# A change to a kernel

A Trainium2 kernel in raw Bass. Each change is traced through the code before it is run; then its result is given, and at the end why.

## The inputs

From the reference program:

~~~python
D_MODEL = 1024
BATCH = 1
SEQ = 512
DEPTH = 2
DEC_BATCH = 8
DEC_SEQ = 8
PAST_LEN = 512
PAGE_SIZE = 128
N_MIXERS = 2
N_NSA_LAYERS = (DEPTH + 1) // 2
N_GDN_LAYERS = DEPTH // 2
NSA_HEAD_DIM = 64
NSA_HEADS = D_MODEL // NSA_HEAD_DIM
NSA_KV_GROUPS = 4
NSA_Q_WIDTH = NSA_HEADS * NSA_HEAD_DIM
NSA_KV_WIDTH = NSA_KV_GROUPS * NSA_HEAD_DIM
NSA_N_KV = 6
NSA_CACHED = 4
NSA_IN = NSA_Q_WIDTH + NSA_N_KV * NSA_KV_WIDTH + 3 * NSA_HEADS
CMP_BLOCK = 32
CMP_STRIDE = 16
SEL_BLOCK = 64
SEL_TOP_N = 8
WINDOW = 512
NSA_Q_BLOCK = 64
FORCE_BONUS = 1e4
REL_BUCKETS = 32
REL_MAX_DIST = 128
GDN_HEAD_K = 128
GDN_HEAD_V = 128
GDN_QK_HEADS = D_MODEL // GDN_HEAD_K
GDN_V_HEADS = 2 * GDN_QK_HEADS
GDN_QK_W = GDN_QK_HEADS * GDN_HEAD_K
GDN_V_W = GDN_V_HEADS * GDN_HEAD_V
GDN_CONV = 4
GDN_CONV_CH = 2 * GDN_QK_W + GDN_V_W
GDN_IN = GDN_CONV_CH + GDN_V_W + 2 * GDN_V_HEADS
GDN_CHUNK = 64
FFN_HIDDEN = 4 * D_MODEL
RMS_EPS = 1e-6
NEG_INF = -1e30
~~~

The reference program's inputs, by name, type and shape:

~~~text
x_prompt: float32 [1, 512, 1024]
x_sample: float32 [8, 8, 1024]
cache_kv: float32 [1, 40, 128, 4, 4, 64]
cache_win: float32 [1, 8, 512, 2, 4, 64]
state_ssm: float32 [1, 8, 16, 128, 128]
state_conv: float32 [1, 8, 3, 4096]
page_table: int32 [8, 4]
rel_bias: float32 [32, 16]
norm_mix: float32 [2, 1024]
norm_ffn: float32 [2, 1024]
norm_final: float32 [1024]
nsa_w_in: float32 [1, 1024, 2608]
nsa_w_out: float32 [1, 1024, 1024]
nsa_cmp_w1: float32 [1, 2, 32, 64, 64]
nsa_cmp_w2: float32 [1, 2, 64, 64]
nsa_cmp_pe: float32 [1, 2, 32, 64]
gdn_w_in: float32 [1, 1024, 6176]
gdn_conv_w: float32 [1, 4, 4096]
gdn_a_log: float32 [1, 16]
gdn_dt_bias: float32 [1, 16]
gdn_norm_w: float32 [1, 128]
gdn_w_out: float32 [1, 2048, 1024]
ffn_w1: float32 [2, 1024, 4096]
ffn_w2: float32 [2, 4096, 1024]
~~~

## The kernel

This version passes the check below. Parts that the changes do not touch are left out, as marked.

~~~python
from contextlib import ExitStack
import numpy as np
import concourse.bass as bass
from concourse import mybir
F32 = mybir.dt.float32
I32 = mybir.dt.int32
ALU = mybir.AluOpType
ACT = mybir.ActivationFunctionType
AX = mybir.AxisListType.X
D = 1024
KD = D // 128
TP = 512
# ... lines 13 to 27 left out
SLOTS = 4
# ... lines 29 to 86 left out
def release_semaphores(S, keep=()):
    kept = S.dense[keep].semaphores() if keep else []
    gone = [s for s in S.held if not any(s is k for k in kept)]
    S.nc.clear_and_free_semaphores(gone)
    S.nc.all_engine_barrier(sem_only=True)
    S.held = kept
def keep_busy(S, times, bank, at=0):
    n = (512 - at) // 32
    for _ in range(times):
        S.nc.tensor.matmul(S.ps[:, bank, at:at + 32 * n], S.ones[:], S.ones[:, 0:32].unsqueeze(1).broadcast_to([128, n, 32]),
                           start=True, stop=True, skip_group_check=True)
class Dense:
    def __init__(self, S, name, weights, kslots):
        self.weights = S.dram[weights]
        self.kslots, self.groups = kslots, self.weights.shape[0] // kslots
        self.prefetched = False
        self.units = kslots * self.groups
        self.loaded = [S.sem(f"{name}_w{i}_loaded") for i in range(SLOTS)]
        self.product = S.sem(f"{name}_product")
        self.bank_free = S.sem(f"{name}_bank_free")
        self.wait_step = S.sem(f"{name}_sp_step")
# ... lines 108 to 111 left out
class DenseStages(dict):
    def __init__(self, S, kslots):
        self.S, self.kslots = S, kslots
# ... lines 115 to 120 left out
def dense_prefetch(sp, S, nxt, prev=None):
    for u in range(SLOTS):
        if prev is not None:
            v = prev.units - SLOTS + (u - prev.units) % SLOTS
            sp.wait_ge(prev.product, 2 * (v // prev.kslots + 1))
        sp.dma_start(S.ring[:, u], nxt.weights[u]).then_inc(nxt.loaded[u], 16)
    nxt.prefetched = True
def dense_loads(sp, S, d):
# ... lines 129 to 142 left out
    if iters > 1:
        per = 2 * d.body_groups()
        with sp.Fori(1, iters) as it:
            for v in range(body):
                prev = v - SLOTS
# ... lines 148 to 151 left out
def dense_products(pe, S, d, moving, scaled=None, between=None):
# ... lines 153 to 155 left out
    def group(it, g):
        for ks in range(d.kslots):
# ... lines 158 to 164 left out
            for m in range(2):
# ... lines 166 to 168 left out
                for k in range(KD):
# ... lines 170 to 173 left out
                    first, last = ks == 0 and k == 0, ks == d.kslots - 1 and k == KD - 1
# ... lines 175 to 183 left out
        for it in range(iters):
# ... lines 185 to 195 left out
def dense_chunks(eng, S, d, emit, after=None, ready=None):
# ... lines 197 to 199 left out
    if after is None:
        eng.sem_inc(d.bank_free, 4)
    if ready is not None:
        eng.wait_ge(*ready)
    def body(it, groups):
        for g in range(groups):
            for m in range(2):
                eng.wait_ge(made, it * (2 * gb) + 2 * g + m + 1 + base)
# ... lines 208 to 219 left out
class Norm:
    def __init__(self, S, name, index):
        self.index = index
        self.squared = S.sem(f"{name}_squared")
        self.summed = S.sem(f"{name}_summed")
        self.mean = S.sem(f"{name}_mean")
        self.root = S.sem(f"{name}_root")
        self.scaled = S.sem(f"{name}_scaled")
def norm_scalar(act, S, n, arrived=None):
    for k in range(KD):
        if arrived is not None:
            act.wait_ge(arrived[k], 16)
        S.nc.scalar.activation(S.xn[:, k], S.x[:, k], ACT.Square).then_inc(n.squared, 1)
# ... lines 233 to 241 left out
def norm_vector(dve, S, n, between=None):
    v = S.nc.vector
    dve.wait_ge(n.summed, 1)
    v.tensor_scalar(S.rstd[:, 1].rearrange("p (h t) -> p h t", h=2), S.pairs[:, 0], 1.0 / D, EPS, ALU.mult, ALU.add).then_inc(n.mean, 1)
# ... lines 246 to 253 left out
class Setup:
    def __init__(self, S, sb):
        self.table, self.line = sb("table", [64, 16]), sb("line", [16, LREV])
        self.line_sel = sb("line_sel", [64, LREV])
        self.ones_set, self.table_set, self.table_zero = S.sem("ones_set"), S.sem("table_set"), S.sem("table_zero")
        self.x_in = [S.sem(f"x{k}_in") for k in range(KD)]
        self.norm_in, self.line_in, self.const_in = S.sem("norm_in"), S.sem("line_in"), S.sem("const_in")
        self.line_mm, self.line_sb = S.sem("line_mm"), S.sem("line_sb")
        self.line_out, self.bias_in = S.sem("line_out"), S.sem("bias_in")
        S.pages_in = S.sem("pages_in")
        self.squared, self.added, self.summed = S.sem("x_squared"), S.sem("x_added"), S.sem("x_summed")
        self.weighted = S.sem("x_weighted")
        self.mean, self.root, self.rstd = S.sem("x_mean"), S.sem("x_root"), S.sem("x_rstd")
# ... lines 267 to 322 left out
def setup_vector(dve, S, u, bank_free):
    v = S.nc.vector
    dve.wait_ge(u.norm_in, 16)
    for k in range(KD):
        dve.wait_ge(u.x_in[k], 16)
        v.tensor_scalar(S.xn[:, k], S.x[:, k], S.normw[:, k:k + 1], None, ALU.mult).then_inc(u.weighted, 1)
# ... lines 329 to 342 left out
def nsa_in_stage(S):
# ... lines 344 to 358 left out
    prompt_in, product, bias_set = sem("cmp_prompt_in"), sem("cmp_product"), sem("cmp_bias_set")
    other_half, added, silu_done = sem("cmp_other_half"), sem("cmp_added"), sem("cmp_silu_done")
    second_mm, stored = sem("cmp_second_mm"), sem("cmp_stored")
    with ExitStack() as ctx:
# ... lines 363 to 384 left out
        block = ctx.enter_context(nc.Block(no_gpsimd_drain=True))
# ... lines 386 to 592 left out
def prompt_attention_stage(S):
    nc = S.nc
    NJ = PT * 4
    with ExitStack() as ctx:
# ... lines 597 to 619 left out
        S.keys_in, S.rows_in, S.blocks_in = ([sem(f"da_{k}_in{b}") for b in range(KV_BUFFERS)] for k in ("keys", "rows", "blocks"))
        block = ctx.enter_context(nc.Block(no_gpsimd_drain=True))
# ... lines 622 to 812 left out
        def _(dve):
# ... lines 814 to 891 left out
            def out_copy(m):
                dve.wait_ge(pv, 2 * m + 2)
                dve.wait_ge(cpv, m + 1)
                v.tensor_copy(S.xn[:, m, 0:TP], S.ps[:, OB + m % 2, :]).then_inc(o_out, 1)
# ... lines 896 to 924 left out
def decode_attention_stage(S):
    nc = S.nc
    WINDOWS = [(0, 1), (1, 1), (0, 0), (1, 0)] + [(n, br) for n in range(2, NSEQ) for br in (1, 0)]
    NW = len(WINDOWS)
    last = {n: max(w for w in range(NW) if WINDOWS[w][0] == n) for n in range(NSEQ)}
    with ExitStack() as ctx:
        sb = lambda name, shape: ctx.enter_context(nc.sbuf_tensor(name, shape, F32))
# ... lines 932 to 957 left out
        block = ctx.enter_context(nc.Block(no_gpsimd_drain=True))
        out_d = S.dense["nsa_out"]
        @block.sync
        def _(sp):
            for n in range(1, NSEQ):
                if n >= KV_BUFFERS:
                    sp.wait_ge(pv, last[n - KV_BUFFERS] + 1)
                kv_load(sp, S, n)
            sp.wait_ge(pv, last[4] + 1)
            sp.dma_start(S.x[:].rearrange("p k t -> p (k t)"), S.x_dram[:]).then_inc(x_back, 16)
            for n, slots in ((5, (2, 3)), (6, (0, 1))):
                sp.wait_ge(pv, last[n] + 1)
# ... lines 970 to 974 left out
        def _(pool):
# ... lines 976 to 990 left out
            def selection(n):
                if n >= 2:
                    pool.wait_ge(cached, WINDOWS.index((n - 2, 0)) + 1)
# ... lines 994 to 1006 left out
        def _(pe):
# ... lines 1008 to 1094 left out
            for w in range(2, NW + 5):
# ... lines 1096 to 1103 left out
                for n in range(NSEQ):
                    if last[n] + 4 == w:
# ... lines 1106 to 1108 left out
        def _(act):
# ... lines 1110 to 1127 left out
            def out_copy(n):
                act.wait_ge(o_turned, n + 1)
                for half in range(2):
                    p = slice(64 * half, 64 * half + 64)
                    a_.activation(
                        S.xn[p, :, n * TD + TP:n * TD + TP + TD].rearrange("p (k h) t -> p k h t", k=2),
# ... lines 1134 to 1140 left out
            for w in range(2, NW + 5):
# ... lines 1142 to 1145 left out
                for n in range(NSEQ):
                    if last[n] + 4 == w:
                        out_copy(n)
        @block.vector
        def _(dve):
# ... lines 1151 to 1171 left out
            def combine(n):
                bank = S.ps[:, OB + n % 2, :]
                dve.wait_ge(pv, last[n] + 1)
# ... lines 1175 to 1225 left out
            for w in range(2, NW + 4):
                if w < NW:
                    scores(w)
                for n in range(NSEQ):
                    if last[n] + 3 == w:
# ... lines 1231 to 1238 left out
class Seven:
    def __init__(self, S, name):
        self.weights = S.dram["w_" + name]
        self.units = self.weights.shape[0]
        self.prefetched = False
        self.loaded = [S.sem(f"{name}_w{i}_loaded") for i in range(SLOTS)]
        self.product = S.sem(f"{name}_product")
    def semaphores(self):
        return [*self.loaded, self.product]
class Block7:
    def __init__(self, kind, part, index, units):
        self.kind, self.part, self.index, self.units = kind, part, index, units
def mlp_blocks():
    blocks, u = [], 0
    for part in range(2):
        for i in range(8):
            blocks.append(Block7("up", part, i, [u]))
            u += 1
        for i in range(4):
            blocks.append(Block7("down", part, i, [u, u + 1]))
            u += 2
    return blocks
ON_VECTOR = 6
class Final:
    STARTS, WIDTHS = (0, 128, 256, 384, 448), (128, 128, 128, 64, 128)
    def __init__(self, S, x_sum, prod):
        sums = x_sum[:].rearrange("p a b t -> p (a b t)").rearrange("p (k t) -> p k t", t=T)
        self.sq = [sums[:, k] for k in range(6)] + [prod[:, 0, k] for k in range(2)]
        self.diag = prod[:, 1].rearrange("p a t -> p (a t)")[:, 0:640].rearrange("p (c t) -> p c t", c=5)
        self.columns = lambda kind: S.rstd[:, 1, 5 * kind:5 * kind + 5]
        flat = S.ps[:].rearrange("p b c -> p (b c)")
        self.sum = lambda c: flat[:, 384 * c:384 * c + 1]
        self.sums = flat[:, 0:1920].rearrange("p (c t) -> p c t", c=5)[:, :, 0]
        self.rows = S.pairs[:, 1]
        sem = lambda name: S.sem(f"final_{name}")
        self.squared, self.added, self.weighted = sem("squared"), sem("added"), sem("weighted")
        self.summed, self.mean, self.root, self.rstd = sem("summed"), sem("mean"), sem("root"), sem("rstd")
        self.diagonal, self.spread, self.copied = sem("diagonal"), sem("spread"), sem("copied")
        self.halves = sem("halves")
        self.scaled, self.scaled_last, self.out = sem("scaled"), sem("scaled_last"), sem("y_out")
def final_weight(S, k):
    return S.normw[:, 4 * KD + k:4 * KD + k + 1]
def final_squares(act, S, f, pair, done):
    act.wait_ge(*done)
    for k in (2 * pair, 2 * pair + 1):
        S.nc.scalar.activation(f.sq[k], S.x[:, k], ACT.Square).then_inc(f.squared, 1)
        S.nc.scalar.activation(S.xn[:, k], S.x[:, k], ACT.Copy, scale=final_weight(S, k)).then_inc(f.weighted, 1)
# ... lines 1286 to 1293 left out
def final_scalar(act, S, f, c21, c12):
    a_ = S.nc.scalar
    act.wait_ge(c21, 24)
    a_.activation(f.sq[7], S.x[:, 7], ACT.Square).then_inc(f.squared, 1)
    a_.activation(f.sq[6][:, 0:HT], S.x[:, 6, 0:HT], ACT.Square).then_inc(f.squared, 1)
    a_.activation(S.xn[:, 7], S.x[:, 7], ACT.Copy, scale=final_weight(S, 7)).then_inc(f.weighted, 1)
    a_.activation(S.xn[:, 6, 0:HT], S.x[:, 6, 0:HT], ACT.Copy, scale=final_weight(S, 6)).then_inc(f.weighted, 1)
    act.wait_ge(c12, 24)
    a_.activation(f.sq[6][:, HT:T], S.x[:, 6, HT:T], ACT.Square).then_inc(f.squared, 1)
    a_.activation(S.xn[:, 6, HT:T], S.x[:, 6, HT:T], ACT.Copy, scale=final_weight(S, 6)).then_inc(f.weighted, 1)
# ... lines 1304 to 1307 left out
    for k in range(ON_VECTOR, KD):
        act.wait_ge(f.scaled_last, k - ON_VECTOR + 1)
        act.dma_start(S.out["y"][:, k, :], S.xn[:, k]).then_inc(f.out, 16)
def final_tensor(pe, S, f, c12):
    nc = S.nc
    pe.wait_ge(c12, 23)
# ... lines 1314 to 1335 left out
def final_vector(dve, S, f):
# ... lines 1337 to 1349 left out
    for k in range(ON_VECTOR):
        v.tensor_tensor(S.xn[:, k], S.xn[:, k], S.rstd[:, 0], ALU.mult).then_inc(f.scaled, 1)
def final_gpsimd(pool, S, f):
# ... lines 1353 to 1357 left out
    for k in range(ON_VECTOR, KD):
        S.nc.gpsimd.tensor_tensor(S.xn[:, k], S.xn[:, k], S.rstd[:, 0], ALU.mult).then_inc(f.scaled_last, 1)
def final_stores(sp, S, f):
    for k in range(ON_VECTOR):
# ... lines 1362 to 1368 stand in the diff
    blocks = mlp_blocks()
    ups = [n for n, k in enumerate(blocks) if k.kind == "up"]
    downs = [n for n, k in enumerate(blocks) if k.kind == "down"]
    up_no, down_no = {n: i for i, n in enumerate(ups)}, {n: i for i, n in enumerate(downs)}
    last_block = {u: n for n, k in enumerate(blocks) for u in k.units}
    ups_to = lambda n: sum(1 for m in ups if m <= n)
    downs_to = lambda n: sum(1 for m in downs if m <= n)
    with ExitStack() as ctx:
        sb = lambda name, shape: ctx.enter_context(nc.sbuf_tensor(f"{name}{layer}", shape, F32))
# ... lines 1378 to 1382 left out
        xq = S.xn[:].rearrange("p (a m) (h t) -> p a (m h) t", m=2, h=2)
# ... lines 1384 to 1386 left out
        squared, sq_added, mean_mm, mean, root, rstd = (sem(k) for k in ("squared", "sq_added", "mean_mm", "mean", "root", "rstd"))
        w_summed, p1_read, u2_set, u3_set = sem("w_summed"), sem("p1_read"), sem("u2_set"), sem("u3_set")
        c11_up, c11_down, c22, c21, c12 = sem("c11_up"), sem("c11_down"), sem("c22"), sem("c21"), sem("c12")
# ... lines 1390 to 1396 stand in the diff
                     5: wsum[:, slot, 0], 6: wsum[:, slot, 1], 3: wsum[:, slot, 2]}[p]
            return where[:, 128 * k:128 * k + 128]
        def moving(kind, p, pair):
# ... lines 1400 to 1406 left out
        def _(sp):
# ... lines 1408 to 1412 left out
            if nxt is not None:
                for u in range(SLOTS):
                    sp.wait_ge(d.product, 7 * (last_block[d.units - SLOTS + u] + 1))
                    sp.dma_start(S.ring[:, u], nxt.weights[u]).then_inc(nxt.loaded[u], 16)
                nxt.prefetched = True
# ... lines 1418 to 1420 left out
        def _(pe):
            for n, blk in enumerate(blocks):
                base = 4 * (n % 2)
                for unit in blk.units:
                    pe.wait_ge(d.loaded[unit % SLOTS], 16 * (unit // SLOTS + 1))
                pairs = 4 * len(blk.units)
                opening = blk.kind == "down" and blk.index == 0
                for p, begin, end in FIRST_DOWN_RUNS if opening else [(p, 0, pairs) for p in PRODUCTS]:
                    if n >= 2 and begin == 0:
                        if p == 1 and up_no.get(n - 2) is not None:
                            pe.wait_ge(c11_up, ups_to(n - 2))
                        elif p == 1:
                            pe.wait_ge(c11_down, downs_to(n - 2))
                        elif p == 5:
                            pe.wait_ge(c12, n - 1)
                        elif p == 6:
                            pe.wait_ge(u3_set, n - 1)
                        elif p == 4:
                            pe.wait_ge(c21, n - 1)
# ... lines 1440 to 1443 left out
                    elif p == 3:
                        pe.wait_ge(c22, n + 1)
                    if p in SUMMED:
                        pe.wait_ge(w_summed, 4 * blk.units[-1] + SUMMED[p])
                    if n == 0 and p in (1, 5):
                        keep_busy(S, 2, 4, HT)
                    if n == 0 and p in X_SUMMED:
                        pe.wait_ge(x_summed, X_SUMMED[p])
                    if n == 0 and p == 2:
                        pe.wait_ge(weighted_odd, 4)
                    if n == 1 and p == 6:
                        pe.wait_ge(mean, 2)
                    for pair in range(begin, end):
                        if n == 0 and p == 1:
                            pe.wait_ge(weighted, pair + 1)
                        if blk.kind == "down" and blk.index == 0:
                            pe.wait_ge(hidden, 5 * (8 * blk.part + pair) + HIDDEN[p])
                        mm = nc.tensor.matmul(S.ps[:, base + BANK[p], 0:HT], stationary(p, blk.units[pair // 4], pair % 4),
                                              moving(blk.kind, p, pair), start=pair == 0 and p in OPENS,
                                              stop=pair == pairs - 1, skip_group_check=True)
                    if end == pairs:
                        mm.then_inc(d.product, 1)
                if n == 0:
                    pe.wait_ge(sq_added, KD - 1)
                    for half in range(2):
                        mm = nc.tensor.matmul(S.ps[:, 5 + 2 * half, 0:HT], S.ones[:], sq[:, 0, half * HT:half * HT + HT],
                                              start=True, stop=True)
                    mm.then_inc(mean_mm, 1)
            if final:
                final_tensor(pe, S, final, c12)
            else:
                pe.wait_ge(c11_down, len(downs) - 1)
                keep_busy(S, 2, 0)
        @block.scalar
        def _(act):
            for k in range(1, KD, 2):
                nc.scalar.activation(S.xn[:, k], S.x[:, k], ACT.Copy,
                                     scale=S.normw[:, index * KD + k:index * KD + k + 1]).then_inc(weighted_odd, 1)
            for k in range(KD):
                nc.scalar.activation(sq[:, k], S.x[:, k], ACT.Square).then_inc(squared, 1)
            for n, blk in enumerate(blocks):
                base = 4 * (n % 2)
                if n == 1:
# ... lines 1487 to 1489 left out
                if n >= 2:
                    act.wait_ge(u3_set, n - 1)
# ... lines 1492 to 1498 left out
                if final and n > tail:
                    act.wait_ge(hidden, 5 * len(ups))
                    final_squares(act, S, final, n - tail - 1, (c12, n))
            if final:
                final_scalar(act, S, final, c21, c12)
        @block.gpsimd
        def _(pool):
            g = nc.gpsimd
            def sum_weights(unit):
# ... lines 1508 to 1510 left out
                g.tensor_tensor(quad[:, slot, 2], quad[:, slot, 0], quad[:, slot, 2], ALU.subtract).then_inc(w_summed, 1)
                pool.wait_ge(w_summed, 4 * unit + 1)
                g.tensor_tensor(wsum[:, slot, 1], wsum[:, slot, 0], quad[:, slot, 0], ALU.subtract).then_inc(w_summed, 1)
                pool.wait_ge(w_summed, 4 * unit + 3)
                g.tensor_tensor(wsum[:, slot, 2], quad[:, slot, 1], wsum[:, slot, 1], ALU.subtract).then_inc(w_summed, 1)
            sum_weights(0)
            for k in range(1, KD):
                pool.wait_ge(squared, k + 1)
                if k > 1:
                    pool.wait_ge(sq_added, k - 1)
                g.tensor_tensor(sq[:, 0], sq[:, 0], sq[:, k], ALU.add).then_inc(sq_added, 1)
            for n, blk in enumerate(blocks):
                if n + 1 < len(blocks):
                    for unit in blocks[n + 1].units:
# ... lines 1525 to 1527 left out
                if blk.kind == "up":
# ... lines 1529 to 1531 left out
                    pool.wait_ge(c12, n + 1)
# ... lines 1533 to 1535 left out
                else:
                    i, m = down_no[n], 2 * blk.index
# ... lines 1538 to 1540 left out
                    pool.wait_ge(u3_set, n + 1)
                    pool.wait_ge(c22, n + 1)
                    x2 = S.x[:, m + 1].rearrange("p (h t) -> p h t", h=2)
                    g.tensor_tensor(x2, x2, u3[:, n % 2:n % 2 + 1, :].broadcast_to([128, 2, HT]), ALU.add).then_inc(x_added, 1)
            if final:
                final_gpsimd(pool, S, final)
        @block.vector
        def _(dve):
            v = nc.vector
            for k in range(0, KD, 2):
                v.tensor_scalar(S.xn[:, k], S.x[:, k], S.normw[:, index * KD + k:index * KD + k + 1], None,
                                ALU.mult).then_inc(weighted, 1)
            dve.wait_ge(weighted, 4)
            v.tensor_tensor(x_sum[:, 0], xq[:, :, 1], xq[:, :, 0], ALU.subtract).then_inc(x_summed, 1)
            dve.wait_ge(weighted_odd, 4)
            dve.wait_ge(x_summed, 1)
            v.tensor_tensor(x_sum[:, 1], xq[:, :, 3], x_sum[:, 0], ALU.subtract).then_inc(x_summed, 1)
            v.tensor_tensor(xq[:, :, 1], xq[:, :, 3], xq[:, :, 1], ALU.subtract).then_inc(x_summed, 1)
            dve.wait_ge(x_summed, 2)
# ... lines 1560 to 1575 left out
            for n, blk in enumerate(blocks):
                a, b, c, e = (S.ps[:, 4 * (n % 2) + k, 0:HT] for k in range(4))
                up = blk.kind == "up"
                steps = STEP if up or blk.index else FIRST_DOWN_STEP
                after = lambda p: dve.wait_ge(d.product, 7 * n + steps[p])
                i = up_no[n] if up else down_no[n]
                m = 2 * blk.index
                if not up:
                    after(5)
                    x22 = S.x[:, m + 1, HT:T]
                    v.tensor_tensor(x22, x22, c, ALU.add).then_inc(c22, 1)
# ... lines 1587 to 1599 left out
                v.tensor_tensor(u3[:, n % 2], p1[:, n % 2], b, ALU.add).then_inc(u3_set, 1)
                if up:
                    dve.wait_ge(u3_set, n + 1)
                    v.tensor_tensor(prod[:, i % 2, 1, HT:T], u3[:, n % 2], c, ALU.add).then_inc(c22, 1)
                    after(4)
                    v.tensor_tensor(prod[:, i % 2, 1, 0:HT], u3[:, n % 2], e, ALU.add).then_inc(c21, 1)
# ... lines 1606 to 1609 left out
                    v.tensor_tensor(prod[:, i % 2, 0, HT:T], u2[:, n % 2], c, ALU.add).then_inc(c12, 1)
# ... lines 1611 to 1618 left out
                else:
# ... lines 1620 to 1622 left out
                    v.tensor_tensor(x21, x21, e, ALU.add).then_inc(c21, 1)
                    if final and n == len(blocks) - 1:
                        final_half(dve, S, final)
                    after(3)
                    x12 = S.x[:, m, HT:T]
                    v.tensor_tensor(x12, x12, c, ALU.add).then_inc(c12, 1)
# ... lines 1629 to 1635 stand in the diff
    per = pairs // 4
    blocks = [range(per * i, per * i + per) for i in range(4)]
    block_of = lambda unit: unit // per
    with ExitStack() as ctx:
        sb = lambda k, shape: ctx.enter_context(nc.sbuf_tensor(f"{name}_{k}", shape, F32))
        last_sum = sb("last_sum", [128, pairs, HT])
        first_sums = sb("first_sums", [128, 2, pairs, HT])[:] if room is None else room
        sums = [first_sums[:, 0], first_sums[:, 1], last_sum[:]]
        wsum = sb("wsum", [128, SLOTS, 3, 512])
        p1, u2, u3 = sb("p1", [128, 2, HT]), sb("u2", [128, 2, HT]), sb("u3", [128, 2, HT])
        quad = S.ring[:].rearrange("p s (q c) -> p s q c", q=4)
        by_pair = [a.rearrange("p (g e) t -> p g e t", g=q.shape[1]) for a in sums]
# ... lines 1648 to 1654 stand in the diff
                     5: wsum[:, slot, 0], 6: wsum[:, slot, 1], 3: wsum[:, slot, 2]}[p]
            return where[:, 128 * k:128 * k + 128]
# ... lines 1657 to 1663 left out
        def _(sp):
            if not d.prefetched:
                dense_prefetch(sp, S, d)
            if back is not None:
                sp.wait_ge(*back)
# ... lines 1669 to 1672 left out
            for u in range(SLOTS):
                sp.wait_ge(d.product, 7 * (block_of(d.units - SLOTS + u) + 1))
                sp.dma_start(S.ring[:, u], nxt.weights[u]).then_inc(nxt.loaded[u], 16)
            nxt.prefetched = True
        @block.tensor
        def _(pe):
            for n, units in enumerate(blocks):
# ... lines 1680 to 1682 left out
                for p in order(n):
                    if n >= 2:
                        if p == 1:
                            pe.wait_ge(c11, n - 1)
                        elif p == 5:
                            pe.wait_ge(c12, n - 1)
                        elif p == 6:
                            pe.wait_ge(u3_set, n - 1)
                        elif p == 4:
                            pe.wait_ge(c21, n - 1)
# ... lines 1693 to 1696 left out
                    elif p == 3:
                        pe.wait_ge(c22, n + 1)
# ... lines 1699 to 1702 left out
                    for pair in range(pairs):
                        mm = nc.tensor.matmul(S.ps[:, base + BANK[p], 0:HT], stationary(p, units[pair // 4], pair % 4),
                                              moving(p, pair), start=pair == 0 and p in OPENS, stop=pair == pairs - 1,
                                              skip_group_check=True)
                    mm.then_inc(d.product, 1)
            pe.wait_ge(c11, 3)
            keep_busy(S, 2, 0)
        @block.scalar
        def _(act):
            for n in range(4):
                act.wait_ge(d.product, 7 * n + 1)
                if n >= 2:
                    act.wait_ge(u3_set, n - 1)
                nc.scalar.activation(p1[:, n % 2], S.ps[:, 4 * (n % 2), 0:HT], ACT.Copy).then_inc(p1_read, 1)
        @block.gpsimd
        def _(pool):
            g = nc.gpsimd
            def sum_weights(n):
                slots = [unit % SLOTS for unit in blocks[n]]
                for unit in blocks[n]:
# ... lines 1723 to 1737 left out
            if back is not None:
                pool.wait_ge(x_back, 16)
            for n in range(4):
# ... lines 1741 to 1745 left out
                pool.wait_ge(u3_set, n + 1)
                pool.wait_ge(c22, n + 1)
# ... lines 1748 to 1750 left out
        def _(dve):
# ... lines 1752 to 1758 left out
            if back is not None:
                dve.wait_ge(x_back, 16)
            for n in range(4):
                a, b, c, e = (S.ps[:, 4 * (n % 2) + k, 0:HT] for k in range(4))
                after = lambda p: dve.wait_ge(d.product, 7 * n + order(n).index(p) + 1)
# ... lines 1764 to 1766 left out
                v.tensor_tensor(x22, x22, c, ALU.add).then_inc(c22, 1)
# ... lines 1768 to 1774 left out
                v.tensor_tensor(x11, x11, a, ALU.add).then_inc(c11, 1)
                after(7)
                v.tensor_tensor(u3[:, n % 2], p1[:, n % 2], b, ALU.add).then_inc(u3_set, 1)
# ... lines 1778 to 1780 left out
                v.tensor_tensor(x21, x21, e, ALU.add).then_inc(c21, 1)
                after(3)
                x12 = S.x[:, m, HT:T]
                v.tensor_tensor(x12, x12, c, ALU.add).then_inc(c12, 1)
            dve.wait_ge(c12, 4)
def gdn_in_stage(S):
    nc = S.nc
    d = S.dense["gdn_in"]
    z = S.dense["gdn_z"]
    sem = lambda name: S.sem(f"gi_{name}")
# ... lines 1791 to 1798 left out
    with ExitStack() as ctx:
        sb = lambda name, shape: ctx.enter_context(nc.sbuf_tensor(f"gi_{name}", shape, F32))
# ... lines 1801 to 1818 left out
        xq = S.xn[:].rearrange("p (a m) (h t) -> p a (m h) t", m=2, h=2)
# ... lines 1820 to 1825 left out
        u2_set, u3_set, c11, c22, c21, c12 = (sem(k) for k in ("u2_set", "u3_set", "c11", "c22", "c21", "c12"))
# ... lines 1827 to 1833 left out
        block = ctx.enter_context(nc.Block(no_gpsimd_drain=True))
# ... lines 1835 to 1849 left out
        def _(sp):
# ... lines 1851 to 1859 left out
            def conv_out(hg, first, last, blocks_done):
                sp.wait_ge(last_set, 2 * blocks_done)
                rows, at = S.out["conv"][hg][:, first:last], slice(8 * hg + first, 8 * hg + last)
# ... lines 1863 to 1885 left out
        def _(pe):
            def after_block(n):
                b, e_ = (S.ps[:, 4 * ((n + 1) % 2) + k, :] for k in (1, 3))
                if n >= 1:
                    pe.wait_ge(u3_set, min(n, NB))
                    pe.wait_ge(c21, min(n, NB))
# ... lines 1892 to 1897 left out
                if n == GATE_MM:
                    pe.wait_ge(loaded, 96)
                    for out, half in halves_of:
                        for k in range(KD):
                            mm = nc.tensor.matmul(out[0:2 * GV, 0:HT], abw[:, k, :], S.xn[:, k, half * HT:half * HT + HT],
# ... lines 1903 to 1950 left out
            for n in range(NB):
                base = 4 * (n % 2)
                pe.wait_ge(d.loaded[n % SLOTS], 16 * (n // SLOTS + 1))
                for p in PRODUCTS:
                    if n >= 2:
                        if p == 1:
                            pe.wait_ge(c11, n - 1)
                        elif p == 5:
                            pe.wait_ge(c12, n - 1)
                        elif p == 6:
                            pe.wait_ge(u3_set, n - 1)
                        elif p == 4:
                            pe.wait_ge(c21, n - 1)
# ... lines 1964 to 1986 left out
            pe.wait_ge(u3_set, NB)
            pe.wait_ge(c21, NB)
            unit_sums(14)
            pe.wait_ge(c11, NB - 1)
            pe.wait_ge(c12, NB - 1)
            unit_sums(15)
            pe.wait_ge(c12, NB)
            keep_busy(S, 8, 6)
        @block.scalar
        def _(act):
            a_ = nc.scalar
            for k in range(1, KD, 2):
                a_.activation(S.xn[:, k], S.x[:, k], ACT.Copy, scale=S.normw[:, 2 * KD + k:2 * KD + k + 1]).then_inc(weighted_odd, 1)
# ... lines 2000 to 2015 left out
            def unit_square(e):
# ... lines 2017 to 2025 left out
                n, m = ORDER.index((c // 8, c % 8 // 2)), c % 2
# ... lines 2027 to 2035 left out
            for n in range(NB + 4):
# ... lines 2037 to 2044 left out
                if n < NB:
                    act.wait_ge(d.product, 7 * n + STEP[1])
                    if n:
                        act.wait_ge(u3_set, n)
# ... lines 2049 to 2060 left out
                if n < NB:
                    act.wait_ge(d.product, 7 * n + STEP[5])
                    if n:
                        act.wait_ge(c22, n)
# ... lines 2065 to 2087 left out
                if n < NB:
# ... lines 2089 to 2091 left out
                    a_.activation(prod[:, 0, 0:HT], S.ps[:, base, 0:HT], ACT.Copy).then_inc(c11, 1)
# ... lines 2093 to 2100 left out
        def _(pool):
# ... lines 2102 to 2114 left out
            def normalise(n):
# ... lines 2116 to 2131 left out
                pool.wait_ge(c11, n + 1)
                pool.wait_ge(c12, n + 1)
# ... lines 2134 to 2158 left out
            for k in range(4):
                g.tensor_tensor(S.xn[:, k], S.xn[:, k], S.rstd[:, 1], ALU.mult).then_inc(xn_scaled, 1)
        @block.vector
        def _(dve):
            v = nc.vector
            for k in range(0, KD, 2):
                v.tensor_scalar(S.xn[:, k], S.x[:, k], S.normw[:, 2 * KD + k:2 * KD + k + 1], None, ALU.mult).then_inc(weighted, 1)
# ... lines 2166 to 2199 left out
            for n in range(NB + 4):
# ... lines 2201 to 2246 left out
                if n < NB:
                    dve.wait_ge(p1_read, n + 1)
                    dve.wait_ge(p6_read, n + 1)
                    if n:
                        dve.wait_ge(c12, n)
# ... lines 2252 to 2254 left out
                if n < NB:
                    after(7)
                    if n:
                        dve.wait_ge(c21, n)
                    v.tensor_tensor(u3[:], p1[:], b, ALU.add).then_inc(u3_set, 1)
                    dve.wait_ge(u3_set, n + 1)
# ... lines 2261 to 2263 left out
                    v.tensor_tensor(prod[:, 1, HT:T], u3[:], p5[:], ALU.add).then_inc(c22, 1)
                    after(4)
                    v.tensor_tensor(prod[:, 1, 0:HT], u3[:], e_, ALU.add).then_inc(c21, 1)
                    after(3)
                    dve.wait_ge(u2_set, n + 1)
                    v.tensor_tensor(prod[:, 0, HT:T], u2[:], c, ALU.add).then_inc(c12, 1)
# ... lines 2270 to 2284 left out
class Counted:
    def __init__(self, S, name, steps):
        self.order = {e: {step: i + 1 for i, step in enumerate(names)} for e, names in steps.items()}
        self.sem = {e: S.sem(f"{name}_{e}") for e in steps}
# ... lines 2289 to 2302 left out
def wait_step(eng, c, e, job, step=None):
    n = len(c.order[e])
    k = 0 if step is None else c.order[e][step]
    eng.wait_ge(c.sem[e], job * n + (n + k))
# ... lines 2307 to 2316 left out
def gdn_stage(S):
    nc = S.nc
    zd, out_d = S.dense["gdn_z"], S.dense["gdn_out"]
    with ExitStack() as ctx:
# ... lines 2321 to 2339 left out
        NQ = Counted(S, "gdn_norm_seq", NORM_STEPS)
# ... lines 2341 to 2344 left out
        S.seq_stored = (seq_out, 64)
# ... lines 2346 to 2348 left out
        block = ctx.enter_context(nc.Block(no_gpsimd_drain=True))
# ... lines 2350 to 2369 left out
        def _(sp):
            for hg in range(4):
# ... lines 2372 to 2376 left out
                for u in (2 * hg, 2 * hg + 1):
# ... lines 2378 to 2380 left out
                    nxt = zd if u + SLOTS < 8 else out_d
                    unit = u + SLOTS if u + SLOTS < 8 else u - SLOTS
                    sp.dma_start(S.ring[:, u % SLOTS], nxt.weights[unit]).then_inc(nxt.loaded[u % SLOTS], 16)
# ... lines 2384 to 2388 left out
        def _(pool):
            g = nc.gpsimd
            def g_rows(c, b, i, job, hg, pr):
                rows = rows_of(c)
                prev, pj = before(b, hg, pr)
                wait_step(pool, prev, "pe", pj, "value" if prev is Q else "kcum")
# ... lines 2395 to 2398 left out
            def pairs(c, b, job):
# ... lines 2400 to 2444 left out
            for c in (*C, Q):
                pool.sem_inc(c.sem["pool"], len(c.order["pool"]))
# ... lines 2447 to 2449 left out
            for hg in range(4):
                qkv = S.gq[:, 8 * hg:8 * hg + 8]
                for pr in range(3):
# ... lines 2453 to 2461 left out
                    if hg == 0 and pr < 2:
                        for k in range(4 + 2 * pr, 6 + 2 * pr):
                            g.tensor_tensor(S.xn[:, k], S.xn[:, k], S.rstd[:, 1], ALU.mult).then_inc(xn_ready, 1)
# ... lines 2465 to 2477 left out
        def _(pe):
            ident = S.c("ident")
            def tile_products(c, b, i, job, hg, pr, qkv):
# ... lines 2481 to 2483 left out
                prev, pj = before(b, hg, pr)
                if pr:
                    wait_step(pe, prev, "vec", pj, "u")
# ... lines 2487 to 2495 left out
                if pr:
                    wait_step(pe, prev, "vec", pj, "state3")
# ... lines 2498 to 2504 left out
            def tile_front(c, b, i, job, hg, pr, qkv):
                rows, blocks = rows_of(c), blocks_of(c)
# ... lines 2507 to 2511 left out
                prev, pj = before(b, hg, pr)
# ... lines 2513 to 2516 left out
                wait_step(pe, prev, "act", pj, "kcum")
# ... lines 2518 to 2630 left out
            for c in (*C, Q, *N, NQ):
                pe.sem_inc(c.sem["pe"], len(c.order["pe"]))
            pe.sem_inc(zm_used, 2)
            pe.sem_inc(ue_used, 2)
            def z_products(hg):
                for c in range(4):
                    n = 4 * hg + c
                    unit, pair = n // 2, 3 - c % 2
                    for k in range(KD):
# ... lines 2640 to 2649 left out
                        for half in range(2):
                            mm = nc.tensor.matmul(S.pairs[:, pair, half, :],
                                                  S.ring[:, unit % SLOTS, k * 256 + (c % 2) * 128:k * 256 + (c % 2) * 128 + 128],
                                                  S.xn[:, k, half * HT:half * HT + HT], start=k == 0, stop=k == KD - 1)
# ... lines 2654 to 2732 left out
        def _(act):
            a_ = nc.scalar
            def tile_front(c, b, i, job, hg, pr):
                rows = rows_of(c)
                B, w = buf[b], 4 * rows
                prev, pj = before(b, hg, pr)
                wait_step(act, c, "pe", job, "vturn")
                wait_step(act, prev, "pe", pj, "value")
# ... lines 2741 to 2745 left out
                wait_step(act, prev, "pe", pj, "out")
# ... lines 2747 to 2792 left out
            for c in (*C, Q, *N, NQ):
                act.sem_inc(c.sem["act"], len(c.order["act"]))
            def silu_z(hg, c):
# ... lines 2796 to 2801 left out
                a_.activation(halves(zs[:, c]), S.pairs[:, 3 - c % 2], ACT.Silu).then_inc(z_out, 1)
# ... lines 2803 to 2841 left out
        def _(dve):
            v = nc.vector
            def pair_weights(c, b, i, job, hg, pr):
                rows = rows_of(c)
                prev, pj = before(b, hg, pr)
                wait_step(dve, c, "pe", job, "kk")
                wait_step(dve, prev, "pe", pj)
# ... lines 2849 to 2854 left out
            def front(c, b, i, job, hg, pr):
                rows = rows_of(c)
                B = buf[b]
                prev, pj = before(b, hg, pr)
                wait_step(dve, c, "act", job, "decay")
                wait_step(dve, c, "pe", job, "kk")
                wait_step(dve, prev, "pe", pj, "value")
# ... lines 2862 to 2865 left out
            def query_key(c, b, job, hg, pr):
                rows = rows_of(c)
                pairs = lambda x: x.rearrange("p (a e t) -> p a e t", a=2, e=2)
                prev, pj = before(b, hg, pr)
                if prev is not Q:
                    wait_step(dve, prev, "pe", pj, "out")
# ... lines 2872 to 2874 left out
                done(v.tensor_tensor(pairs(flat(B_(b, "qk"), rows)), qk, pairs(flat(B_(b, "u"), rows)), ALU.mult), c, "vec")
# ... lines 2876 to 2937 left out
            for c in (*C, Q, *N, NQ):
                dve.sem_inc(c.sem["vec"], len(c.order["vec"]))
            for hg in range(4):
                for pr in range(3):
# ... lines 2942 to 2962 left out
                    if (hg, pr) in LATE_AT:
                        unit_length(16 - LATE + LATE_AT.index((hg, pr)))
# ... lines 2965 to 2983 left out
                last = norm_sum(NQ, 0, 3) if hg == 3 else iter(())
                for _ in range(2):
                    next(last, None)
                for j in range(4):
# ... lines 2988 to 2990 left out
                    for h in range(2):
                        dve.wait_ge(seq_mm, hg * 8 + 2 * j + h + 1)
                        part = seq_state[:, j, 4 * h:4 * h + 4, :]
                        v.tensor_tensor(part, part, S.ps[:, 2 * h, :].rearrange("p (n v) -> p n v", n=4),
# ... lines 2995 to 3004 stand in the diff
    with ExitStack() as ctx:
        S.held = []
        S.sem = lambda name: new_semaphore(S, name)
        sb = lambda name, shape, dt=F32: ctx.enter_context(nc.sbuf_tensor(name, shape, dt))
        S.ps = ctx.enter_context(nc.psum_tensor("ps", [128, 8, 512], F32))
        S.pairs = S.ps[:].rearrange("p (a b) c -> p a b c", b=2)[:, :, :, 0:HT]
        S.x = sb("x", [128, KD, T])
        S.xn = sb("xn", [128, KD, T])
        S.ring = sb("ring", [128, SLOTS, 8 * 256])
        S.rstd = sb("rstd", [128, 2, T])
        S.ones = sb("ones", [128, 128])
        S.eps = sb("eps", [128, 1])
        S.cst = sb("cst", [128, dram["cst"].shape[1]])
        S.c = lambda name: S.cst[:, CCOL[name][0]:CCOL[name][1]]
        S.normw = sb("normw", [128, 5 * KD])
        S.near_dram = nc.dram_tensor("near_scratch", [H * 128, NEAR], F32)
        S.rows_dram = nc.dram_tensor("rows_scratch", [H * TD, ROW + 1], F32)
        S.gate_dram = nc.dram_tensor("gate_scratch", [TS, 3 * H], F32)
        S.x_dram = nc.dram_tensor("x_scratch", [128, KD * T], F32)
        S.dense = DenseStages(S, {"nsa_in": 1, "gdn_z": 1})
        with ExitStack() as nsa:
            sbn = lambda name, shape, dt=F32: nsa.enter_context(nc.sbuf_tensor(name, shape, dt))
# ... lines 3027 to 3036 left out
            nsa_in_stage(S)
            prompt_attention_stage(S)
            decode_attention_stage(S)
        release_semaphores(S, "nsa_out")
        q = S.xn[:].rearrange("p (g a m) (h t) -> p g a (m h) t", g=1, m=2, h=2)
# ... lines 3042 to 3047 stand in the diff
            with ExitStack() as gates:
                sbt = lambda name, shape: gates.enter_context(nc.sbuf_tensor(name, shape, F32))
                S.gdec, S.beta, S.upto, S.rest, S.pairw = (sbt(f"gdn_{k}_tok", [128, PT + 1, GV])
                                                           for k in ("g", "beta", "upto", "rest", "pair"))
                S.total, S.total_seq = sbt("gdn_total", [128, PT, GV]), sbt("gdn_total_seq", [128, NSEQ, GV])
                S.gnormw = sbt("gdn_gnormw", [128, 1])
# ... lines 3054 to 3062 stand in the diff
                                .reshape(kslots * (n // 256), 128, 2048))
def quadrants(w):
# ... lines 3065 to 3165 left out
~~~

## The check

Each version is built for the chip and then run in the instruction-level simulator with its race detector on. The run must end, and the outputs must be finite and agree with the reference within bounds. A version can fail by a data race, a semaphore race, a deadlock, NaN or inf, wrong values, a read of memory that it has not written, or a refusal by the build. The simulator fills memory that was never written with NaN and refuses most reads of bytes that still belong to an earlier tile.

## Change 1, to the kernel above

~~~diff
--- before.py
+++ after.py
@@ -1362,7 +1362,7 @@
         sp.wait_ge(f.scaled, k + 1)
         sp.dma_start(S.out["y"][:, k, :], S.xn[:, k]).then_inc(f.out, 16)
     sp.wait_ge(f.out, 16 * KD)
-def mlp_stage(S, layer, index, nxt):
+def mlp_stage(S, layer, index, nxt, block=None):
     nc = S.nc
     d = S.dense[f"mlp{layer}"]
     sem = lambda name: S.sem(f"mlp{layer}_{name}")
@@ -1390,7 +1390,7 @@
         normal, hidden, x_added = sem("normal"), sem("hidden"), sem("x_added")
         final = Final(S, x_sum, prod) if nxt is None else None
         tail = len(blocks) - 4
-        block = ctx.enter_context(nc.Block(no_gpsimd_drain=True))
+        block = block or ctx.enter_context(nc.Block(no_gpsimd_drain=True))
         def stationary(p, unit, k):
             slot = unit % SLOTS
             where = {1: quad[:, slot, 0], 2: quad[:, slot, 1], 7: quad[:, slot, 2], 4: quad[:, slot, 3],
@@ -1629,7 +1629,7 @@
             dve.wait_ge(c12, len(blocks))
             if final:
                 final_vector(dve, S, final)
-def add_seven_stage(S, name, pairs, q, nxt, room=None, back=None):
+def add_seven_stage(S, name, pairs, q, nxt, room=None, back=None, block=None):
     nc = S.nc
     d = S.dense[name]
     sem = lambda k: S.sem(f"{name}_{k}")
@@ -1648,7 +1648,7 @@
         summed, w_summed, p1_read, u2_set, u3_set = (sem(k) for k in ("summed", "w_summed", "p1_read", "u2_set", "u3_set"))
         c11, c22, c21, c12, x_added, x_back = (sem(k) for k in ("c11", "c22", "c21", "c12", "x_added", "x_back"))
         order = lambda n: PRODUCTS if n else (1, 2, 5, 6, 7, 4, 3)
-        block = ctx.enter_context(nc.Block(no_gpsimd_drain=True))
+        block = block or ctx.enter_context(nc.Block(no_gpsimd_drain=True))
         def stationary(p, unit, k):
             slot = unit % SLOTS
             where = {1: quad[:, slot, 0], 2: quad[:, slot, 1], 7: quad[:, slot, 2], 4: quad[:, slot, 3],
@@ -2995,10 +2995,10 @@
                                         ALU.add).then_inc(seq_add, 1)
                 for _ in last:
                     pass
-def gdn_out_stage(S):
+def gdn_out_stage(S, block):
     q = S.gq[:].rearrange("p (g e m) (h t) -> p g e (m h) t", g=4, m=2, h=2)[:, :, 2:4]
     add_seven_stage(S, "gdn_out", 8, q, S.dense["mlp1"],
-                    back=S.seq_stored, room=S.xn[:].rearrange("p (s a) (h t) -> p s (a h) t", s=2, h=2))
+                    block=block, back=S.seq_stored, room=S.xn[:].rearrange("p (s a) (h t) -> p s (a h) t", s=2, h=2))
 def build(nc, dram, out):
     S = Tiles()
     S.nc, S.dram, S.out = nc, dram, out
@@ -3042,6 +3042,7 @@
         add_seven_stage(S, "nsa_out", 4, q, S.dense["mlp0"])
         mlp_stage(S, 0, 1, S.dense["gdn_in"])
         release_semaphores(S, "gdn_in")
+        last = ctx.enter_context(ExitStack())
         with ExitStack() as gdn:
             sbg = lambda name, shape: gdn.enter_context(nc.sbuf_tensor(name, shape, F32))
             S.gq = sbg("gdn_qkv", [128, 32, T])
@@ -3054,9 +3055,10 @@
                 S.shared = sbt("gdn_shared", [128, SHARED])
                 gdn_in_stage(S)
                 gdn_stage(S)
-            gdn_out_stage(S)
-        release_semaphores(S, "mlp1")
-        mlp_stage(S, 1, 3, None)
+            release_semaphores(S, "gdn_out")
+            block = last.enter_context(nc.Block(no_gpsimd_drain=True))
+            gdn_out_stage(S, block)
+        mlp_stage(S, 1, 3, None, block)
 def units(w, kslots):
     k, n = w.shape
     return np.ascontiguousarray(w.reshape(kslots, 8, 128, n // 256, 256).transpose(3, 0, 2, 1, 4)
~~~

### Trace

**Step 1. The hunks.**
- `mlp_stage` takes `block=None` and uses `block or ctx.enter_context(nc.Block(...))`.
- `add_seven_stage` gets the same argument.
- `gdn_out_stage` takes a block and passes it on, with `back=S.seq_stored` and `room` over `S.xn` unchanged.
- `build` opens `last = ctx.enter_context(ExitStack())` before the `gdn` stack.
- `release_semaphores(S, "mlp1")` between the two stages is gone. `release_semaphores(S, "gdn_out")` now runs after `gdn_stage` and before `gdn_out_stage`. One block, entered on `last`, holds gdn_out and mlp1, and mlp1 is traced after the `gdn` stack has given back `S.gq`.

**Step 2. Which semaphores does the moved release touch?** The function computes `kept = S.dense[keep].semaphores()` and `gone = [s for s in S.held if not any(s is k for k in kept)]`, then clears and frees `gone`. With `keep="gdn_out"`, the kept ones are those that `gdn_out` lists as its dense stage. `gdn_stage` has already prefetched gdn_out weights into the ring: `nxt = zd if u + SLOTS < 8 else out_d`, `.then_inc(nxt.loaded[u % SLOTS], 16)`. For u = 4..7 the unit is 0..3 and the slots are 0..3. Those `loaded` counts have to survive, and the keep argument names exactly that stage. This part closes.

**Step 3. Is anything else carried from gdn_stage into gdn_out?** `S.dense["mlp1"]` is first named in the call in `gdn_out_stage`, so its semaphores, if built lazily by the dictionary, come after the clear and start fresh. The other carrier is `S.seq_stored = (seq_out, 64)`, set in `gdn_stage`. It is handed over as `back`, and the SP code of `add_seven_stage` does `if back is not None: sp.wait_ge(*back)`. So SP waits for `seq_out >= 64` inside gdn_out, after the new clear.

**Step 4. Is seq_out in `gone`?** The line that creates it is left out. The visible way of making semaphores is `S.sem = lambda name: new_semaphore(S, name)`, with `S.held = []` set beside it, and every printed stage makes its own through it. `seq_out` is not one of the dense stage's own `loaded` or `product` semaphores, so the identity test does not keep it. On that reading it is cleared to 0 and freed.

**Step 5. Values by hand.** The count 64 is four DMA completions of 16, the state stores of `gdn_stage`. All of them are issued in the gdn_stage block, before the release.
- If all four have landed, `seq_out` is 64 at the clear, 0 afterwards, and nothing adds to it again.
- If the last one is still in flight, its +16 lands after the clear and the value reaches 16 at most.
- If all four were late, the clear would precede all 64. The wait would then pass, but the first stores belong to earlier head groups, with whole groups of work after them.

In the ordinary case SP stands at `wait_ge(seq_out, 64)` with 0 or 16. In the old order the wait came before the release, so the value was intact.

**Step 6. Does the stop spread?** SP would next load x back and raise `x_back`; those lines are left out, but both `pool.wait_ge(x_back, 16)` and `dve.wait_ge(x_back, 16)` are printed. DVE stands before its loop, so `u3_set`, `c11`, `c22` and `c12` stay 0. ACT at n = 2 needs `u3_set >= 1`. PE at n = 2, p = 1 needs `c11 >= 1`, and for n = 0, p = 3 it needs `c22 >= 1`. No engine reaches mlp1. The number could be reused by a new semaphore after the free, but gdn_out's small counters (`c11` to 4, `u3_set` to 4) depend on DVE and cannot reach 64 while DVE stands. `w_summed` belongs to Pool, and whether the allocator would hand it that number is not shown.

**Step 7. Is the clear itself a race?** A DMA's increment lands with its data, about 2 µs plus the transfer time after issue, as the Trainium skill's DMA page says, and a block end with `no_gpsimd_drain=True` is not shown to wait for it. Nothing printed in `gdn_stage` waits for `seq_out`. The clear may therefore be unordered with the last store's increments, a semaphore race. Lines 2384 to 2388 are left out, so it is possible rather than settled.

**Step 8. Would the merged stages race if the wait were met?** Take gdn_out's last trip, n = 3. ACT waits for `d.product >= 22` and `u3_set >= 2`, copies p1, and goes straight on to mlp1's `nc.scalar.activation(S.xn[:, k], S.x[:, k], ACT.Copy, ...)` for k = 1, 3, 5, 7 with no wait. DVE is then still adding into `S.x` for block 3 (`x22`, `x21`), and PE still reads `first_sums`, which is `room`, that is `S.xn`. The block end that ordered these is gone. This is a data race.

**Step 9. Scratch and PSUM.** mlp1's `wsum`, `prod` and `x_sum` take space freed by `S.gq` and gdn_out's buffers. SP loads ring slot 0 for mlp1 once `product >= 7 * 3 = 21` (units 8, unit 4 in block 2), so Pool's `sum_weights(0)` can write while PE runs block 3. In mlp1, PE has no bank guard for n < 2, and block 1 opens banks 4 to 7 while gdn_out's block 3 may still be read there. PE's tail waits only for `c11 >= 3`. mlp1's own x and weight waits delay some of this, but do not close the ACT access of step 8.

**Step 10. The block object.** Decorating a second function per engine on one block is builder behaviour that the printed lines do not settle. The trace does not rest on it.

**Step 11. Weighing.** Three faults stand. The data races of steps 8 and 9 are met only after gdn_out has run. The clear of `seq_out` comes earlier, and it leaves SP waiting for 64 on a counter emptied to at most a remainder. A semaphore race at the clear is the nearest rival, depending on left-out lines. The forecast is that the run stops in gdn_out with SP, then DVE, Pool, PE and ACT, waiting for ever.

Verdict before the run: it deadlocks (chance of passing: 3 in 100).

### Result

The version failed with a semaphore race.

~~~text
SemaphoreRace: Pool (I-17870) clears semaphore 185:gdn_seq_out from 64 to 0 but is not ordered after these increments of it, which may then land after it:
  SP (I-11245) (incremented it to 64)
~~~

## Trying a fix

Step 7 found this fault: Pool (I-17870) clears 185:gdn_seq_out from 64 to 0, unordered after SP's (I-11245) increments. The repair tried here keeps that semaphore through the release. Steps 8 and 9 name the next faults, so mlp1's engines must also wait for gdn_out's last results.

~~~diff
--- before.py
+++ after.py
@@ -85,6 +85,6 @@
     S.held.append(S.nc.alloc_semaphore(name))
     return S.held[-1]
-def release_semaphores(S, keep=()):
-    kept = S.dense[keep].semaphores() if keep else []
+def release_semaphores(S, keep=(), also=()):
+    kept = [*(S.dense[keep].semaphores() if keep else []), *also]
     gone = [s for s in S.held if not any(s is k for k in kept)]
     S.nc.clear_and_free_semaphores(gone)
@@ -1363,5 +1363,5 @@
         sp.dma_start(S.out["y"][:, k, :], S.xn[:, k]).then_inc(f.out, 16)
     sp.wait_ge(f.out, 16 * KD)
-def mlp_stage(S, layer, index, nxt, block=None):
+def mlp_stage(S, layer, index, nxt, block=None, prior=()):
     nc = S.nc
     d = S.dense[f"mlp{layer}"]
@@ -1420,4 +1420,6 @@
         @block.tensor
         def _(pe):
+            for done in prior:
+                pe.wait_ge(*done)
             for n, blk in enumerate(blocks):
                 base = 4 * (n % 2)
@@ -1477,4 +1479,6 @@
         @block.scalar
         def _(act):
+            for done in prior:
+                act.wait_ge(*done)
             for k in range(1, KD, 2):
                 nc.scalar.activation(S.xn[:, k], S.x[:, k], ACT.Copy,
@@ -1505,4 +1509,6 @@
         def _(pool):
             g = nc.gpsimd
+            for done in prior:
+                pool.wait_ge(*done)
             def sum_weights(unit):
                 slot = unit % SLOTS
@@ -1548,4 +1554,6 @@
         def _(dve):
             v = nc.vector
+            for done in prior:
+                dve.wait_ge(*done)
             for k in range(0, KD, 2):
                 v.tensor_scalar(S.xn[:, k], S.x[:, k], S.normw[:, index * KD + k:index * KD + k + 1], None,
@@ -1784,4 +1792,5 @@
                 v.tensor_tensor(x12, x12, c, ALU.add).then_inc(c12, 1)
             dve.wait_ge(c12, 4)
+    return ((d.product, 28), (p1_read, 4), (u3_set, 4), (c11, 4), (c22, 4), (c21, 4), (c12, 4))
 def gdn_in_stage(S):
     nc = S.nc
@@ -2998,5 +3007,5 @@
 def gdn_out_stage(S, block):
     q = S.gq[:].rearrange("p (g e m) (h t) -> p g e (m h) t", g=4, m=2, h=2)[:, :, 2:4]
-    add_seven_stage(S, "gdn_out", 8, q, S.dense["mlp1"],
+    return add_seven_stage(S, "gdn_out", 8, q, S.dense["mlp1"],
                     block=block, back=S.seq_stored, room=S.xn[:].rearrange("p (s a) (h t) -> p s (a h) t", s=2, h=2))
 def build(nc, dram, out):
@@ -3056,8 +3065,8 @@
                 gdn_in_stage(S)
                 gdn_stage(S)
-            release_semaphores(S, "gdn_out")
+            release_semaphores(S, "gdn_out", S.seq_stored[:1])
             block = last.enter_context(nc.Block(no_gpsimd_drain=True))
-            gdn_out_stage(S, block)
-        mlp_stage(S, 1, 3, None, block)
+            prior = gdn_out_stage(S, block)
+        mlp_stage(S, 1, 3, None, block, prior)
 def units(w, kslots):
     k, n = w.shape
~~~

The kept `gdn_seq_out` still reaches 64 for SP. PE, ACT, Pool and DVE enter mlp1 only after 28 products and four of each result, counts that gdn_out reaches without mlp1. The last Pool addition is likely ordered through DVE's wait before `c21`. The risks are another semaphore cleared too early, hidden by the first message, and how the builder joins two functions per engine on one block. A pass is more likely than not. Chance of passing: 70 in 100.

The patched version passed the check.

The pass bears out that keeping `S.seq_stored[:1]` through the release removes the race: the `prior` waits come after the clear and cannot order it. It also shows, in the simulator only, that two functions per engine on one block work. The patch cures the fault but adds more order than needed: PE, ACT, Pool and DVE wait for all of gdn_out, which gives up the overlap of PE, ACT and Pool with its last block. No run tested the kept semaphore without the `prior` waits, so no run shows which of them are needed. The forecast's guess about Pool's last addition rests on left-out lines.

## Why change 1 failed

A clear must be ordered after every earlier increment of the semaphore; a count that has already arrived is not that order. Before the change, `sp.wait_ge(*back)` stood in front of the release of `"mlp1"` and supplied it.

A chip would be harmed too. By the code, SP waits for 64 on a counter set back to 0. With all increments landed no store raises it again, so it would hang unless the freed number went to a new semaphore that reaches 64 (not run). The Trainium skill's page on DMA says completion increments arrive as each engine's data lands, so late ones can also follow the clear.

The trace in hindsight. Steps 2 to 5 found the right line and the right semaphore, and step 7 named the reported race. The error is in the ranking of steps 7 and 11. Step 7 called the race "possible rather than settled", and step 11 put the hang first, although the race is at the clear and the hang only at the wait after it.

Step 7 held back because lines 2384 to 2388 are left out, and step 5 weighed only which increments had landed at the clear. The checker needs only a missing order, and the message shows the count already at 64. The hand-over `S.seq_stored = (seq_out, 64)` with `sp.wait_ge(*back)` showed before the run that the wait had been deferred past the new clear.

The faults of steps 8 and 9 were not shown by a run: the reported race came first, and the patched version already orders mlp1's PE, ACT, Pool and DVE behind gdn_out. Step 9 is wrong about mlp1's block 1 and DVE's reads: in block 0 PE waits for `weighted`, which DVE raises only after all its reads in gdn_out, so block 1 cannot open banks 4 to 7 while DVE still reads them. What can touch bank 4 earlier is `keep_busy(S, 2, 4, HT)`, which stands before that wait.

To carry over. When a semaphore release moves across a stage boundary, list every semaphore whose wait is handed to a later stage, and either order the clear after that wait, and so after all its increments, or keep the semaphore out of the release. A clear that nothing orders after the increments is reported as a race at the clear, before any hang that the lost count would cause.
